# A change to a kernel

A Trainium2 kernel in Tile for eight cores. Each change is traced through the code before it is run; then its result is given, and at the end why.

## The inputs

From the reference program:

~~~python
D_MODEL = 1024
BATCH = 1
SEQ = 1024
DEPTH = 2
HEAD_DIM = 64
N_DIFF_HEADS = 6
DIFF_QK_DIM = HEAD_DIM // 2
N_GQA_HEADS = 6
N_GQA_KV_HEADS = 2
GQA_GROUP = N_GQA_HEADS // N_GQA_KV_HEADS
N_MEM_HEADS = 4
N_MEM = 256
GRID_W = 64
Q_BLOCK = 128
ROPE_THETA = 10000.0
NORM_EPS = 1e-6
DIFF_W = N_DIFF_HEADS * HEAD_DIM
GQA_W = N_GQA_HEADS * HEAD_DIM
GQA_KV_W = N_GQA_KV_HEADS * HEAD_DIM
MEM_W = N_MEM_HEADS * HEAD_DIM
D_MIX = DIFF_W + GQA_W + MEM_W
IN_SIZES = [DIFF_W, DIFF_W, DIFF_W, DIFF_W, GQA_W, GQA_KV_W, GQA_KV_W, GQA_W, MEM_W, MEM_W]
D_IN = sum(IN_SIZES)
IN_OFFSETS = [int(v) for v in np.cumsum(IN_SIZES)[:-1]]
kernel_name = "hybrid_diffattn_axialgqa_memxattn_encoder"
_drawn_inputs = setup_float32
def setup_float32(seed: int = 0) -> dict:
    key = jax.random.key(0)
    ks = jax.random.split(key, 14)
    f32 = jnp.float32
    n = jax.random.normal
    return {
        "x": n(ks[0], (BATCH, SEQ, D_MODEL), f32),
        "mem": n(ks[1], (BATCH, N_MEM, D_MODEL), f32),
        "pre_norm": 1.0 + 0.02 * n(ks[2], (DEPTH, D_MODEL), f32),
        "w_in": n(ks[3], (DEPTH, D_MODEL, D_IN), f32) * D_MODEL ** -0.5,
        "diff_lambda": 0.1 * n(ks[4], (DEPTH, 4, DIFF_QK_DIM), f32),
        "diff_subln": 1.0 + 0.02 * n(ks[5], (DEPTH, HEAD_DIM), f32),
        "gqa_q_norm": 1.0 + 0.02 * n(ks[6], (DEPTH, HEAD_DIM), f32),
        "gqa_k_norm": 1.0 + 0.02 * n(ks[7], (DEPTH, HEAD_DIM), f32),
        "mem_norm": 1.0 + 0.02 * n(ks[8], (DEPTH, D_MODEL), f32),
        "w_mem_kv": n(ks[9], (DEPTH, D_MODEL, 2 * MEM_W), f32) * D_MODEL ** -0.5,
        "w_out": n(ks[10], (DEPTH, D_MIX, D_MODEL), f32) * D_MIX ** -0.5,
        "post_norm": 1.0 + 0.02 * n(ks[11], (DEPTH, D_MODEL), f32),
    }
def setup_float32(seed=0):
    import zlib
    import numpy as np
    out = dict(_drawn_inputs(seed))
    spreads = {}
    factors = {'gqa_q_norm': 8.0,
     'gqa_k_norm': 8.0,
     'mem_norm': 8.0,
     'diff_lambda': 4.883,
     'diff_subln': 8.0}
    for name, (base, spread) in spreads.items():
        noise = np.random.default_rng([zlib.crc32(name.encode()), seed]).standard_normal(out[name].shape)
        drawn = base * np.exp(spread * noise) if base else spread * noise
        out[name] = __import__('jax').numpy.asarray(drawn.astype(out[name].dtype))
    for name, factor in factors.items():
        out[name] = (out[name] * factor).astype(out[name].dtype)
    return out
def setup_inputs():
    return {k: jnp.asarray(v).astype(jnp.bfloat16) for k, v in setup_float32(0).items()}
~~~

## The kernel

This version passes the check below. Parts that the changes do not touch are left out, as marked.

~~~python
import math
from contextlib import ExitStack
import numpy as np
import concourse.bass as bass
from concourse import mybir
F32 = mybir.dt.float32
BF = mybir.dt.bfloat16
FP16 = mybir.dt.float16
AF = mybir.ActivationFunctionType
ALU = mybir.AluOpType
AX = mybir.AxisListType
GROUPS = [list(range(8))]
EPS = 1e-6
DW = 384 + 390
GW = 256 + 130
MW = 260
BIG, TINY = 1e30, 1e-20
# ... lines 18 to 24 left out
def _tables():
    t = np.arange(1024)
    inv = 10000.0 ** (-np.arange(0, 32, 2, dtype=np.float64) / 32)
    def cs(pos):
        a = pos[:, None] * inv[None, :]
        return np.cos(a), np.sin(a)
    lc, ls = cs(t)
    rc, rs = cs(t // 64)
    cc, s_c = cs(t % 64)
# ... lines 34 to 36 left out
def kernel(tc, ins, outs):
    nc = tc.nc
    out = outs[0]
    V, S, P, T = nc.vector, nc.scalar, nc.gpsimd, nc.tensor
    def bc(ap, axis, n):
        a = ap.unsqueeze(axis)
        shape = list(a.shape)
        shape[axis] = n
        return a.to_broadcast(shape)
    table = nc.inline_tensor(_tables(), name="rope_table")
    eyes = nc.inline_tensor(np.eye(128, dtype=np.float16), name="eye_table")
    with ExitStack() as es:
        cp = es.enter_context(tc.sbuf_pool(name="consts", bufs=1))
        wp = es.enter_context(tc.sbuf_pool(name="weights", bufs=1))
        sb = es.enter_context(tc.sbuf_pool(name="work", bufs=2))
        pp = es.enter_context(tc.psum_pool(name="psum", bufs=1))
        ET = mybir.EngineType
        es.enter_context(tc.manual_schedule(engines={ET.PE, ET.Activation, ET.DVE, ET.SP}))
        def ps_s(dt=F32):
            return pp.tile([128, 512 if dt == F32 else 1024], dt, tag="s", bufs=3, name="ps_s")
        def ps_st():
            return pp.tile([128, 2, 512], F32, tag="st", bufs=2, name="ps_st")
        def ps_pv():
            return pp.tile([128, 512], F32, tag="pv", bufs=1, name="ps_pv")
        x0 = cp.tile([128, 1024], BF, name="x0")
# ... lines 62 to 64 left out
        gpre_r = cp.tile([16, 128], BF, name="gpre_r")
# ... lines 66 to 68 left out
        P.dma_start(out=rope[:], in_=table[bass.ds(pid * 128, 128), :])
# ... lines 70 to 80 left out
        def load_w(l, nm):
            lo, hi = cols[nm]
            t = wp.tile([128, 8, hi - lo], BF, tag="w" + nm, name="w" + nm)
            nc.sync.dma_start(out=t[:], in_=srcs[l][:, :, lo:hi])
            ws[l][nm] = t
        def load_wout(l):
            t = wp.tile([128, 8, 1024], BF, tag="wout", name="wout")
            nc.sync.dma_start(out=t[:], in_=ins["w_out"][l, :, :].rearrange("(k p) c -> p k c", p=128))
            wout.append(t)
        ws = [{}, {}]
        wout = []
        for nm in ("dk", "dv", "dq"):
            load_w(0, nm)
        gmem_r = cp.tile([8, 128], BF, name="gmem_r")
        nc.scalar.dma_start(out=gmem_r[:], in_=ins["mem_norm"][0, :].rearrange("(k p) -> k p", p=128))
        gkn = cp.tile([128, 2, 64], BF, name="gkn")
        nc.scalar.dma_start(out=gkn[:], in_=ins["gqa_k_norm"][:, :].partition_broadcast(128))
        gqn = cp.tile([128, 2, 64], BF, name="gqn")
        nc.scalar.dma_start(out=gqn[:], in_=ins["gqa_q_norm"][:, :].partition_broadcast(128))
        sln = cp.tile([128, 2, 64], BF, name="sln")
        nc.scalar.dma_start(out=sln[:], in_=ins["diff_subln"][:, :].partition_broadcast(128))
        dlm = cp.tile([128, 2, 4, 32], BF, name="dlm")
        nc.scalar.dma_start(out=dlm[:], in_=ins["diff_lambda"][:, :, :].partition_broadcast(128))
        load_w(0, "g")
        memt = cp.tile([128, 2, 1024], BF, name="memt")
        nc.sync.dma_start(out=memt[:], in_=ins["mem"][0, :, :].rearrange("(t p) d -> p t d", p=128))
        wmem = cp.tile([128, 8, 128], BF, name="wmem")
        gpost = cp.tile([128, 2, 1024], BF, name="gpost")
# ... lines 109 to 116 left out
        P.memset(mhalf[:], -0.5)
        pd_ = cp.tile([128, DW], FP16, name="pd_")
        pg_ = cp.tile([128, GW], FP16, name="pg_")
        P.memset(pd_[:, 384:], 1.0)
        qbd = cp.tile([128, 3, 4, 128], FP16, name="qbd")
        V.memset(qbd[:], 0.0)
        identb = cp.tile([128, 128], BF, name="identb")
        V.tensor_copy(identb[:], ident[:])
        def rsqrt(ss, n, scale, tag):
            a = sb.tile([128, n], F32, tag=tag + "a", name=tag + "a")
            P.tensor_scalar(a[:], ss, scale, EPS, ALU.mult, ALU.add)
            r = sb.tile([128, n], F32, tag=tag + "r", name=tag + "r")
            P.tensor_tensor(r[:], a[:], mhalf[:, :n], ALU.pow)
            return r
        gT = cp.tile([128, 16], F32, name="gT")
        pt = ps_s(BF)
        T.transpose(pt[:, :16], gpre_r[:], identb[:16, :16])
# ... lines 134 to 139 left out
        ones16 = cp.tile([128, 128], FP16, name="ones16")
        ones32 = cp.tile([1, 128], F32, name="ones32")
        qg = cp.tile([128, 6, 128], FP16, name="qg")
# ... lines 143 to 145 left out
        subg = cp.tile([128, 2, 64], F32, name="subg")
        neglam = cp.tile([128, 2], F32, name="neglam")
        def axial_tables(g, l, scale, nm):
# ... lines 149 to 151 left out
            P.tensor_scalar(gf[:], g[:, l, :], scale, 0.0, ALU.mult, ALU.add)
            P.tensor_tensor(c[:], acos, gf[:], ALU.mult)
# ... lines 154 to 156 left out
            P.tensor_tensor(s4[:, :, 0, :], a4[:, :, 0, :], g4[:, :, 1, :], ALU.mult)
            P.tensor_tensor(s4[:, :, 1, :], a4[:, :, 1, :], g4[:, :, 0, :], ALU.mult)
            return c, s
        big = cp.tile([128, 8 * (DW + GW)], FP16, name="big")
        dall = big[:, 0 : 8 * DW].rearrange("p (r f) -> p r f", r=8)
        gall = big[:, 8 * DW :].rearrange("p (r f) -> p r f", r=8)
        mall = cp.tile([128, 8, MW], FP16, name="mall")
        junk = cp.tile([128, 1024], FP16, name="junk")
        fin = cp.tile([128, 4, 8, 256], BF, name="fin")
        class Exchange:
# ... lines 167 to 173 left out
            def send(self, i, src):
                self.incs[i] = self.c.remote_dma_broadcast_einops(
                    self.dsts[i], src, remote_sem=self.c.sems[i], repeat="R p f -> S p R f"
                )
            def wait(self, i):
                self.c.wait_inc(self.c.sems[i], self.incs[i], acquire=[self.dsts[i]])
            def close(self):
                self.stack.close()
        def proj(hT, w):
            p = ps_s()
            n = w.shape[2]
            for k in range(8):
                T.matmul(p[:, 0:n], lhsT=hT[:, k, :], rhs=w[:, k, :], start=(k == 0), stop=(k == 7))
            return p
        def rope_lin(xs, nb, o):
            x4 = xs.rearrange("p (b t d) -> p b t d", b=nb, t=2)
            t1 = sb.tile([128, nb, 32], FP16, tag="r1", name="r1")
            t2 = sb.tile([128, nb, 2, 16], FP16, tag="r2", name="r2")
            V.tensor_tensor(t1[:], xs.rearrange("p (b d) -> p b d", b=nb), bc(lcos[:], 1, nb), ALU.mult)
            V.tensor_tensor(t2[:, :, 0, :], x4[:, :, 1, :], bc(lsin[:, 0:16], 1, nb), ALU.mult)
            V.tensor_tensor(t2[:, :, 1, :], x4[:, :, 0, :], bc(lsin[:, 16:32], 1, nb), ALU.mult)
            V.tensor_tensor(o, t1[:].rearrange("p b d -> p (b d)"), t2[:].rearrange("p b t d -> p (b t d)"), ALU.add)
        def rope_axial_a(xs, nh, tab, tag):
# ... lines 197 to 199 left out
            V.tensor_tensor(sq[:], x3, x3, ALU.mult)
            ss = sb.tile([128, nh], F32, tag="hss", name="hss")
            V.tensor_reduce(ss[:], sq[:], AX.X, ALU.add)
            r = rsqrt(ss[:], nh, 1.0 / 64, "h" + tag)
            t1 = sb.tile([128, nh, 64], FP16, tag="r1", name="r1")
            t2 = sb.tile([128, nh, 2, 2, 16], FP16, tag="r2", name="r2")
            x5 = xs.rearrange("p (h b t d) -> p h b t d", h=nh, b=2, t=2)
            s4 = s[:].rearrange("p (b t d) -> p b t d", b=2, t=2)
            V.tensor_tensor(t1[:], x3, bc(c[:], 1, nh), ALU.mult)
            for t in range(2):
                V.tensor_tensor(t2[:, :, :, t, :], x5[:, :, :, 1 - t, :], bc(s4[:, :, t, :], 1, nh), ALU.mult)
            t3 = sb.tile([128, nh, 64], FP16, tag="r3", name="r3")
            V.tensor_tensor(t3[:], t1[:], t2[:].rearrange("p h b t d -> p h (b t d)"), ALU.add)
            return t3, r
        def rope_axial_b(tr, o):
            V.tensor_tensor(o, tr[0][:], bc(tr[1][:], 2, 64), ALU.mult)
        def flip(src, cuts, dt=FP16):
            p = ps_s(dt)
            for i, (lo, hi) in enumerate(cuts):
                T.transpose(p[0 : hi - lo, i * 128 : (i + 1) * 128], src[:, lo:hi], ident[:])
            return p
# ... lines 221 to 225 left out
        def mem_norms():
            ss = cp.tile([128, 2], F32, name="mss")
            for t in range(2):
                S.activation(junk[:], memt[:, t, :], AF.Square, accum_out=ss[:, t : t + 1])
            r = rsqrt(ss[:], 2, 1.0 / 1024, "mr")
            pt = ps_s(BF)
            T.transpose(pt[:, :8], gmem_r[:], identb[:8, :8])
            V.tensor_copy(gM[:], pt[:, :8])
            for t in range(2):
                V.tensor_scalar(mn[:, t, :], memt[:, t, :], r[:, t : t + 1], None, ALU.mult)
        def mem_flip(t, half):
            p = flip(mn[:, t, half * 512 : half * 512 + 512], G128)
            V.tensor_tensor(
                hm[:, t, half * 4 : half * 4 + 4, :],
                p[:, 0:512].rearrange("p (k t) -> p k t", k=4),
                bc(gM[:, 4 * half : 4 + 4 * half], 2, 128),
                ALU.mult,
            )
        def mem_proj():
            p = ps_s()
            for t in range(2):
                for k in range(8):
                    T.matmul(
# ... lines 249 to 254 left out
            S.copy(
# ... lines 256 to 258 left out
            P.tensor_scalar(pm[:], vm[:], rope[:, 193:194], 0.0, ALU.mult, ALU.add)
            pk = ps_s()
            for k in range(8):
                T.matmul(pk[:, 0:256], lhsT=wmem[:, k, :], rhs=hm[:, :, k, :], start=(k == 0), stop=(k == 7))
            V.scalar_tensor_tensor(pm[:, 0:256], pk[:, 0:256], rope[:, 192:193], pm[:, 0:256], ALU.mult, ALU.add)
            A.x.send(2, pm[:])
        class Layer:
            pass
        def begin(L, l, xt, idt, dt):
# ... lines 268 to 270 left out
            S.activation(junk[:], xt[:], AF.Square, accum_out=ss[:])
            L.hT = sb.tile([128, 8, 128], FP16, tag="hT", bufs=1, name="hT")
            for half in range(2):
                p = ps_s(dt)
                for j in range(4):
                    k = half * 4 + j
                    T.transpose(p[:, j * 128 : (j + 1) * 128], xt[:, k * 128 : (k + 1) * 128], idt[:])
                V.tensor_tensor(
                    L.hT[:, half * 4 : half * 4 + 4, :],
                    p[:, 0:512].rearrange("p (k t) -> p k t", k=4),
                    bc(gT[:, 8 * l + 4 * half : 8 * l + 4 * half + 4], 2, 128),
                    ALU.mult,
                )
# ... lines 284 to 290 stand in the diff
            L.od = sb.tile([128, 12, 65], F32, tag="od", bufs=1, name="od")
        def diff_kv_1(L):
            p = proj(L.hT, L.w["dk"])
            xdk = sb.tile([128, 384], FP16, tag="xdk", name="xdk")
            S.activation(xdk[:], p[:, 0:384], AF.Copy, scale=L.rstd[:])
            L.kd = sb.tile([128, 384], FP16, tag="kd", name="kd")
            rope_lin(xdk[:], 12, L.kd[:])
        def diff_kv_2(L):
            p = proj(L.hT, L.w["dv"])
            S.activation(
                pd_[:, 384:].rearrange("p (h d) -> p h d", h=6)[:, :, 0:64],
                p[:, 0:384].rearrange("p (h d) -> p h d", h=6),
# ... lines 303 to 305 left out
        def diff_kv_3(L):
            p = flip(L.kd, G128[:3])
            V.tensor_copy(pd_[:, 0:384], p[:, 0:384])
            L.x.send(0, pd_[:])
        def diff_q_1(L):
            p = proj(L.hT, L.w["dq"])
            xdq = sb.tile([128, 384], FP16, tag="xdk", name="xdq")
            S.activation(xdq[:], p[:, 0:384], AF.Copy, scale=L.rstd[:])
            L.qd = sb.tile([128, 384], FP16, tag="kd", name="qd")
            rope_lin(xdq[:], 12, L.qd[:])
        def diff_q_2(L):
            p = flip(L.qd, G128[:3])
            for j in range(4):
                (V.tensor_copy if j % 2 else S.copy)(
                    qbd[32 * j : 32 * j + 32, :, j, :],
                    p[32 * j : 32 * j + 32, 0:384].rearrange("p (g q) -> p g q", g=3),
                )
        def gqa_kv_1(L):
            p = proj(L.hT, L.w["g"])
            xk = sb.tile([128, 128], FP16, tag="xk", name="xk")
            S.activation(xk[:], p[:, 0:128], AF.Copy, scale=L.rstd[:])
            S.activation(
# ... lines 328 to 336 left out
        def gqa_kv_3(L):
            p = flip(L.kg, G64[:2])
            V.tensor_copy(pg_[0:64, 0:256], p[0:64, 0:256])
            L.x.send(1, pg_[:])
        def gqa_q_1(L):
            p = proj(L.hT, L.w["gq"])
            xgq = sb.tile([128, 384], FP16, tag="xgq", name="xgq")
            S.activation(xgq[:], p[:, 0:384], AF.Copy, scale=L.rstd[:])
            L.gq = sb.tile([128, 384], FP16, tag="gq", name="gq")
            L.qr = rope_axial_a(xgq[:], 6, tabs[L.l][0], "q")
        def gqa_q_2(L):
            rope_axial_b(L.qr, L.gq[:].rearrange("p (h d) -> p h d", h=6))
# ... lines 349 to 358 stand in the diff
            S.activation(L.xmq[:], p[:, 0:256], AF.Copy, scale=L.rstd[:])
            gating(L, p[:, 256:512], 768, 1024)
        def mem_q_2(L):
            p = flip(L.xmq, G128[:2])
            for j in range(2):
                V.tensor_copy(
                    qm[64 * j : 64 * j + 64, :, j, :],
                    p[64 * j : 64 * j + 64, 0:256].rearrange("p (h q) -> p h q", h=2),
# ... lines 367 to 375 stand in the diff
        def values(po, pe, kt2, n, v):
            for u in range(2):
                kt = 2 * kt2 + u
                for j in range(n):
                    T.matmul(
                        po[:, j * 65 : (j + 1) * 65],
                        lhsT=pe[:, u, j * 128 : (j + 1) * 128],
                        rhs=v(kt, j),
                        start=(kt == 0 and j == 0),
                        stop=(kt == 7 and j == n - 1),
                        skip_group_check=True,
                    )
        def diff_values(g):
            return lambda kt, j: dall[:, kt, 384 + (2 * g + j // 2) * 65 : 384 + (2 * g + j // 2) * 65 + 65]
        def diff_attention(L, groups, filler):
            steps = [(g, kt2) for g in groups for kt2 in range(4)]
            pes, pos = {}, {}
            def scores(g, kt2):
                st = ps_st()
                for u in range(2):
                    T.matmul(
                        st[:, u, :],
                        lhsT=dall[:, 2 * kt2 + u, g * 128 : (g + 1) * 128],
                        rhs=qbd[:, g, :, :],
                        start=True,
                        stop=True,
                    )
                pe = sb.tile([128, 2, 512], BF, tag="pe", bufs=4, name="pe")
                S.activation(pe[:], st[:], AF.Exp, scale=32.0**-0.5)
                pes[g, kt2] = pe
            scores(*steps[0])
            for i, (g, kt2) in enumerate(steps):
                if i + 1 < len(steps):
                    scores(*steps[i + 1])
                if filler:
                    filler.pop(0)()
                if kt2 == 0:
                    pos[g] = ps_pv()
                values(pos[g], pes[g, kt2], kt2, 4, diff_values(g))
                if kt2 == 3:
# ... lines 416 to 422 stand in the diff
            rl = sb.tile([128, 6], F32, tag="rl", bufs=1, name="rl")
# ... lines 424 to 466 stand in the diff
                        V.tensor_reduce(mx[:, j, hf : hf + 1], p[:], AX.X, ALU.max)
                nmf = sb.tile([128, 4], F32, tag="nmf", bufs=1, name="nmf")
                V.tensor_reduce(nmf[:], mx[:], AX.X, ALU.max, negate=True)
                p = ps_s()
                for j in range(4):
                    T.matmul(
                        p[0:1, j * 128 : (j + 1) * 128], lhsT=nmf[:, j : j + 1], rhs=ident32[:], start=True, stop=True
# ... lines 474 to 480 stand in the diff
                        T.matmul(
                            st[:, u, :], lhsT=ones32[:], rhs=nrf[:], start=True, stop=False, skip_group_check=True
# ... lines 483 to 499 stand in the diff
                p = ps_s()
                for j in range(2):
                    T.matmul(
                        p[:, j * 256 : (j + 1) * 256],
                        lhsT=qm[:, hp, j, :],
                        rhs=mall[:, 4 * L.l + hp, 0:256],
                        start=True,
                        stop=True,
                    )
                V.tensor_reduce(
                    L.nmm[:, 2 * hp : 2 * hp + 2], p[:].rearrange("p (h m) -> p h m", h=2), AX.X, ALU.max, negate=True
                )
        def mem_row(L):
            p = ps_s()
            for h in range(4):
                T.matmul(
                    p[0:1, h * 128 : (h + 1) * 128], lhsT=L.nmm[:, h : h + 1], rhs=ident[:], start=True, stop=True
                )
            L.nrow = sb.tile([1, 512], FP16, tag="nrow", name="nrow")
            S.copy(L.nrow[:], p[0:1, :])
        def mem_scores(L):
            st = ps_st()
            for t in range(2):
                T.matmul(st[:, t, :], lhsT=ones16[0:1, :], rhs=L.nrow[:], start=True, stop=False, skip_group_check=True)
                for hp in range(2):
                    T.matmul(
                        st[:, t, hp * 256 : (hp + 1) * 256],
                        lhsT=mall[:, 4 * L.l + hp, t * 128 : (t + 1) * 128],
                        rhs=qm[:, hp, :, :],
                        start=False,
                        stop=True,
                        skip_group_check=True,
                    )
            L.pem = sb.tile([128, 2, 512], FP16, tag="pem", bufs=1, name="pem")
            S.activation(L.pem[:], st[:], AF.Exp, scale=0.125)
        def mem_values(L):
            po = ps_s()
            for h in range(4):
                for t in range(2):
                    c0 = t * 130 + (h % 2) * 65
                    T.matmul(
                        po[:, h * 65 : (h + 1) * 65],
                        lhsT=L.pem[:, t, h * 128 : (h + 1) * 128],
                        rhs=mall[:, 4 * L.l + 2 + h // 2, c0 : c0 + 65],
                        start=(t == 0),
                        stop=(t == 1),
                    )
            o4 = po[:, 0:260].rearrange("p (h d) -> p h d", h=4)
            rc = sb.tile([128, 4], F32, tag="rc", name="rc")
            V.reciprocal(rc[:], o4[:, :, 64])
            on = sb.tile([128, 4, 64], FP16, tag="on", name="on")
            V.tensor_tensor(on[:], o4[:, :, 0:64], bc(rc[:], 2, 64), ALU.mult)
            P.tensor_tensor(
                L.mixed[:, 768:1024], on[:].rearrange("p h d -> p (h d)"), L.gate[:, 768:1024], ALU.mult
            )
        def gqa_max_steps(L):
            L.mx = [sb.tile([128, 3, 2], F32, tag=f"mx{kv}", name=f"mx{kv}") for kv in range(2)]
            L.nm = [sb.tile([128, 3], FP16, tag=f"nm{kv}", name=f"nm{kv}") for kv in range(2)]
            def step(kv, j, hf):
                def f():
# ... lines 560 to 567 stand in the diff
                    V.tensor_reduce(L.mx[kv][:, j, hf : hf + 1], p[:], AX.X, ALU.max)
                    if j == 2 and hf == 1:
                        V.tensor_reduce(L.nm[kv][:], L.mx[kv][:], AX.X, ALU.max, negate=True)
                return f
            return [step(kv, j, hf) for kv in range(2) for j in range(3) for hf in range(2)]
        def gqa_row(L, kv):
            p = ps_s()
            for j in range(3):
                T.matmul(
                    p[64:65, j * 128 : (j + 1) * 128], lhsT=L.nm[kv][:, j : j + 1], rhs=ident[:], start=True, stop=True
                )
            S.copy(qg[64:65, 3 * kv : 3 * kv + 3, :], p[64:65, 0:384].rearrange("p (n q) -> p n q", n=3))
        def gqa_attention(L, filler):
            steps = [(kv, kt2) for kv in range(2) for kt2 in range(4)]
            pes, pos = {}, {}
            def scores(kv, kt2):
                st = ps_st()
                for u in range(2):
                    T.matmul(
                        st[:, u, 0:384],
                        lhsT=gall[:, 2 * kt2 + u, kv * 128 : (kv + 1) * 128],
                        rhs=qg[:, 3 * kv : 3 * kv + 3, :],
                        start=True,
                        stop=True,
                    )
                pe = sb.tile([128, 2, 384], FP16, tag="pe", bufs=4, name="pe")
                S.activation(pe[:], st[:, :, 0:384], AF.Exp)
                pes[kv, kt2] = pe
            scores(*steps[0])
            for i, (kv, kt2) in enumerate(steps):
                if i + 1 < len(steps):
                    scores(*steps[i + 1])
                if filler:
                    filler.pop(0)()
                if kt2 == 0:
                    pos[kv] = ps_pv()
                values(
                    pos[kv], pes[kv, kt2], kt2, 3, lambda kt, j: gall[:, kt, 256 + kv * 65 : 256 + kv * 65 + 65]
                )
                if kt2 == 3:
                    o3 = pos[kv][:, 0:195].rearrange("p (h d) -> p h d", h=3)
                    rg = sb.tile([128, 3], F32, tag="rg", name="rg")
                    V.reciprocal(rg[:], o3[:, :, 64])
                    for j in range(3):
                        c0 = 384 + (3 * kv + j) * 64
                        V.scalar_tensor_tensor(
                            L.mixed[:, c0 : c0 + 64],
                            o3[:, j, 0:64],
                            rg[:, j : j + 1],
                            L.gate[:, c0 : c0 + 64],
                            ALU.mult,
                            ALU.mult,
                        )
        def fallback(L):
            _, (bad,) = nc.values_load_multi_w_load_instructions(
                L.badi[0:1, 0:1], engines=[ET.PE, ET.Activation, ET.DVE, ET.Pool, ET.SP], min_val=0, max_val=256
# ... lines 624 to 663 stand in the diff
            xn = sb.tile([128, 1024], FP16 if l == 0 else BF, tag=f"xn{l}", bufs=1, name=f"xn{l}")
            npc = 2 if l == 0 else 4
            wd = 1024 // npc
            for q in range(npc):
                cs = slice(q * wd, (q + 1) * wd)
                V.scalar_tensor_tensor(xn[:, cs], yg[:, cs], ry[:], L.xt[:, cs], ALU.mult, ALU.add)
            L.xn = xn
        A = Layer()
        A.x = Exchange([dall, gall, mall[:]])
        begin(A, 0, x0, identb, BF)
        V.tensor_copy(lcos[:], rope[:, 0:32])
        V.tensor_copy(lsin[:], rope[:, 32:64])
        P.memset(pg_[:], 1.0)
        P.memset(vm[:], 1.0)
        tabs = [[None, axial_tables(gkn, 0, 1.0, "k")], [None, None]]
        diff_kv_1(A)
        diff_kv_2(A)
        diff_kv_3(A)
        hold_loads(pd_[0:1, 0:2])
        nc.sync.dma_start(out=wmem[:], in_=ins["w_mem_kv"][0, :, :].rearrange("(k p) c -> p k c", p=128))
        diff_q_1(A)
        gqa_kv_1(A)
        diff_q_2(A)
        gqa_kv_2(A)
        gqa_kv_3(A)
# ... lines 689 to 698 left out
        nc.sync.dma_start(out=gpost[:], in_=ins["post_norm"][:, :].partition_broadcast(128))
        V.memset(ones16[:], 1.0)
        mem_norms()
        V.memset(qg[:], 0.0)
        V.memset(qm[:], 0.0)
        tabs[0][0] = axial_tables(gqn, 0, 0.125, "q")
        P.memset(ones32[:], 1.0)
        P.tensor_copy(ident32[:], ident[:])
        lprod = cp.tile([128, 2, 2, 32], F32, name="lprod")
        P.tensor_tensor(lprod[:], dlm[:, :, 0::2, :], dlm[:, :, 1::2, :], ALU.mult)
        lsum = cp.tile([128, 4], F32, name="lsum")
        lexp = cp.tile([128, 4], F32, name="lexp")
        def lambdas():
            V.tensor_reduce(lsum[:], lprod[:].rearrange("p a b c -> p (a b) c"), AX.X, ALU.add)
            S.activation(lexp[:], lsum[:], AF.Exp)
            for l in range(2):
                li = 0.8 - 0.6 * math.exp(-0.3 * l)
                P.tensor_scalar(subg[:, l, :], sln[:, l, :], 1.0 - li, 0.0, ALU.mult, ALU.add)
                P.tensor_tensor(
                    neglam[:, l : l + 1], lexp[:, 2 * l + 1 : 2 * l + 2], lexp[:, 2 * l : 2 * l + 1], ALU.subtract
                )
                P.tensor_scalar(neglam[:, l : l + 1], neglam[:, l : l + 1], -li, 0.0, ALU.add, ALU.add)
        mem_flip(0, 0)
# ... lines 722 to 727 stand in the diff
            [
                lambda: mem_flip(1, 0),
                lambda: mem_flip(1, 1),
                lambda: mem_proj(),
                lambda: lambdas(),
                lambda: gqa_q_1(A),
# ... lines 734 to 800 stand in the diff
            B.x.send(2 + q, xt[:, q * 256 : (q + 1) * 256])
        for q in range(4):
            B.x.wait(2 + q)
        B.x.close()
        for q in range(4):
            nc.sync.dma_start(out=ov[:, :, q * 256 : (q + 1) * 256], in_=fin[:, q, :, :])
~~~

## The check

Each version is built for the chip and then run in the instruction-level simulator with its race detector on. The run must end, and the outputs must be finite and agree with the reference within bounds. A version can fail by a data race, a semaphore race, a deadlock, NaN or inf, wrong values, a read of memory that it has not written, or a refusal by the build. The simulator fills memory that was never written with NaN and refuses most reads of bytes that still belong to an earlier tile. Tile gives a tile its slot at its first write; tiles of one tag take their slots in the order in which the code first writes them, while other ready work may be reordered; a deadlock over slots is found when the kernel is built.

## Change 1, to the kernel above

~~~diff
--- before.py
+++ after.py
@@ -284,7 +284,7 @@
             L.rstd = rsqrt(ss[:], 1, 1.0 / 1024, "rx")
             L.half_r = sb.tile([128, 1], F32, tag="half_r", name="half_r")
             P.tensor_scalar(L.half_r[:], L.rstd[:], 0.5, 0.0, ALU.mult, ALU.add)
-            L.raw = sb.tile([128, 1024], FP16, tag="raw", bufs=1, name="raw")
+            L.raw = sb.tile([128, 1024], F32, tag="raw", bufs=1, name="raw")
             L.th = sb.tile([128, 1024], FP16, tag="th", bufs=1, name="th")
             L.gate = sb.tile([128, 1024], FP16, tag="gate", bufs=1, name="gate")
             L.mixed = sb.tile([128, 1024], FP16, tag="mixed", bufs=1, name="mixed")
@@ -349,10 +349,19 @@
         def gqa_q_3(L):
             p = flip(L.gq, G64)
             V.tensor_copy(qg[0:64, :, :], p[0:64, 0:768].rearrange("p (h q) -> p h q", h=6))
-        def gating(L, p, lo, hi):
+        def gating(L, p, lo, hi, g=None):
             S.activation(L.th[:, lo:hi], p, AF.Tanh, scale=L.half_r[:])
-            V.tensor_scalar(L.raw[:, lo:hi], p, L.half_r[:], None, ALU.mult)
-            V.scalar_tensor_tensor(L.gate[:, lo:hi], L.th[:, lo:hi], 1.0, L.raw[:, lo:hi], ALU.add, ALU.mult)
+            V.scalar_tensor_tensor(L.raw[:, lo:hi], L.th[:, lo:hi], 1.0, p, ALU.add, ALU.mult)
+            if g is None:
+                P.tensor_scalar(L.gate[:, lo:hi], L.raw[:, lo:hi], L.half_r[:], 0.0, ALU.mult, ALU.add)
+            else:
+                P.tensor_scalar(L.raw[:, lo:hi], L.raw[:, lo:hi], L.half_r[:], 0.0, ALU.mult, ALU.add)
+                P.tensor_tensor(
+                    L.gate[:, lo:hi].rearrange("p (h d) -> p h d", h=6),
+                    L.raw[:, lo:hi].rearrange("p (h d) -> p h d", h=6),
+                    g,
+                    ALU.mult,
+                )
         def mem_q_1(L):
             p = proj(L.hT, L.w["m"])
             L.xmq = sb.tile([128, 256], FP16, tag="xmq", name="xmq")
@@ -367,9 +376,7 @@
                 )
         def diff_gate(L):
             p = proj(L.hT, L.w["dg"])
-            gating(L, p[:, 0:384], 0, 384)
-            g6 = L.gate[:, 0:384].rearrange("p (h d) -> p h d", h=6)
-            P.tensor_tensor(g6, g6, bc(subg[:, L.l, :], 1, 6), ALU.mult)
+            gating(L, p[:, 0:384], 0, 384, bc(subg[:, L.l, :], 1, 6))
         def gqa_gate(L):
             p = proj(L.hT, L.w["gg"])
             gating(L, p[:, 0:384], 384, 768)
@@ -416,7 +423,7 @@
                     V.tensor_copy(
                         L.od[:, 4 * g : 4 * g + 4, :], pos[g][:, 0:260].rearrange("p (j d) -> p j d", j=4)
                     )
-        def diff_finish(L):
+        def diff_finish_1(L):
             rd = sb.tile([128, 12], F32, tag="rd", bufs=1, name="rd")
             V.reciprocal(rd[:], L.od[:, :, 64])
             L.rd = rd
@@ -424,43 +431,47 @@
             r2 = rd[:].rearrange("p (h t) -> p h t", t=2)
             V.tensor_scalar(rl[:], r2[:, :, 1], neglam[:, L.l : L.l + 1], None, ALU.mult)
             o5 = L.od[:].rearrange("p (h t) d -> p h t d", t=2)
-            d1 = sb.tile([128, 6, 64], F32, tag="d1", bufs=1, name="d1")
+            L.d1 = sb.tile([128, 6, 64], F32, tag="d1", bufs=1, name="d1")
             d2 = sb.tile([128, 6, 64], F32, tag="d2", bufs=1, name="d2")
-            V.tensor_tensor(d1[:], o5[:, :, 0, 0:64], bc(r2[:, :, 0], 2, 64), ALU.mult)
             P.tensor_tensor(d2[:], o5[:, :, 1, 0:64], bc(rl[:], 2, 64), ALU.mult)
-            V.tensor_tensor(d1[:], d1[:], d2[:], ALU.add)
-            V.tensor_tensor(d2[:], d1[:], d1[:], ALU.mult)
+            V.tensor_tensor(L.d1[:], o5[:, :, 0, 0:64], bc(r2[:, :, 0], 2, 64), ALU.mult)
+            L.d2 = d2
+        def diff_finish_2(L):
+            V.tensor_tensor(L.d1[:], L.d1[:], L.d2[:], ALU.add)
+            V.tensor_tensor(L.d2[:], L.d1[:], L.d1[:], ALU.mult)
             ssd = sb.tile([128, 6], F32, tag="ssd", bufs=1, name="ssd")
-            V.tensor_reduce(ssd[:], d2[:], AX.X, ALU.add)
-            rr = rsqrt(ssd[:], 6, 1.0 / 64, "d")
+            V.tensor_reduce(ssd[:], L.d2[:], AX.X, ALU.add)
+            L.rr = rsqrt(ssd[:], 6, 1.0 / 64, "d")
             g6 = L.gate[:, 0:384].rearrange("p (h d) -> p h d", h=6)
-            V.tensor_tensor(d1[:], d1[:], g6, ALU.mult)
+            V.tensor_tensor(L.d1[:], L.d1[:], g6, ALU.mult)
+        def diff_finish_3(L):
             V.tensor_tensor(
-                L.mixed[:, 0:384].rearrange("p (h d) -> p h d", h=6), d1[:], bc(rr[:], 2, 64), ALU.mult
+                L.mixed[:, 0:384].rearrange("p (h d) -> p h d", h=6), L.d1[:], bc(L.rr[:], 2, 64), ALU.mult
             )
-        def diff_check(L):
+        def diff_check_1(L):
             ext = sb.tile([128, 2], F32, tag="ext", name="ext")
             V.tensor_reduce(ext[:, 0:1], L.od[:, :, 64], AX.X, ALU.max)
             V.tensor_reduce(ext[:, 1:2], L.rd[:], AX.X, ALU.max)
-            bad16 = sb.tile([128, 2], FP16, tag="bad16", name="bad16")
-            V.tensor_scalar(bad16[:, 0:1], ext[:, 0:1], BIG, None, ALU.is_gt)
-            V.tensor_scalar(bad16[:, 1:2], ext[:, 1:2], 1.0 / TINY, None, ALU.is_gt)
+            L.bad16 = sb.tile([128, 2], FP16, tag="bad16", name="bad16")
+            V.tensor_scalar(L.bad16[:, 0:1], ext[:, 0:1], BIG, None, ALU.is_gt)
+            V.tensor_scalar(L.bad16[:, 1:2], ext[:, 1:2], 1.0 / TINY, None, ALU.is_gt)
+        def diff_check_2(L):
             p = ps_s()
-            T.matmul(p[0:1, 0:2], lhsT=ones16[:, 0:1], rhs=bad16[:], start=True, stop=True)
+            T.matmul(p[0:1, 0:2], lhsT=ones16[:, 0:1], rhs=L.bad16[:], start=True, stop=True)
             badf = sb.tile([1, 1], F32, tag="badf", name="badf")
             V.tensor_reduce(badf[:], p[0:1, 0:2], AX.X, ALU.add)
             L.badi = sb.tile([1, 1], mybir.dt.int32, tag="badi", name="badi")
             V.tensor_copy(L.badi[:], badf[:])
         def diff_exact(L):
-            for g in range(3):
+            with tc.For_i(0, 3, 1) as g:
                 mx = sb.tile([128, 4, 2], F32, tag="mxf", bufs=1, name="mxf")
                 for j in range(4):
                     for hf in range(2):
                         p = ps_s()
                         T.matmul(
                             p[:],
-                            lhsT=qbd[:, g, j, :],
-                            rhs=dall[:, 4 * hf : 4 * hf + 4, g * 128 : (g + 1) * 128],
+                            lhsT=qbd[:, bass.ds(g, 1), j, :].rearrange("p a q -> p (a q)"),
+                            rhs=dall[:, 4 * hf : 4 * hf + 4, bass.ds(g * 128, 128)],
                             start=True,
                             stop=True,
                         )
@@ -474,7 +485,7 @@
                     )
                 nrf = sb.tile([1, 512], F32, tag="nrf", bufs=1, name="nrf")
                 S.copy(nrf[:], p[0:1, :])
-                po = ps_pv()
+                po = ps_s()
                 for kt2 in range(4):
                     st = ps_st()
                     for u in range(2):
@@ -483,17 +494,23 @@
                         )
                         T.matmul(
                             st[:, u, :],
-                            lhsT=dall[:, 2 * kt2 + u, g * 128 : (g + 1) * 128],
-                            rhs=qbd[:, g, :, :],
+                            lhsT=dall[:, 2 * kt2 + u, bass.ds(g * 128, 128)],
+                            rhs=qbd[:, bass.ds(g, 1), :, :],
                             start=False,
                             stop=True,
                             skip_group_check=True,
                         )
                     pe = sb.tile([128, 2, 512], BF, tag="pe", bufs=4, name="pe")
                     S.activation(pe[:], st[:], AF.Exp, scale=32.0**-0.5)
-                    values(po, pe, kt2, 4, diff_values(g))
-                V.tensor_copy(L.od[:, 4 * g : 4 * g + 4, :], po[:, 0:260].rearrange("p (j d) -> p j d", j=4))
-            diff_finish(L)
+                    values(
+                        po, pe, kt2, 4, lambda kt, j: dall[:, kt, bass.ds(384 + 65 * (j // 2) + g * 130, 65)]
+                    )
+                V.tensor_copy(
+                    L.od[:, bass.ds(g * 4, 4), :], po[:, 0:260].rearrange("p (j d) -> p j d", j=4)
+                )
+            diff_finish_1(L)
+            diff_finish_2(L)
+            diff_finish_3(L)
         def mem_max(L):
             L.nmm = sb.tile([128, 4], FP16, tag="nmm", name="nmm")
             for hp in range(2):
@@ -560,8 +577,8 @@
                     p = ps_s()
                     T.matmul(
                         p[:],
-                        lhsT=qg[0:64, 3 * kv + j, :],
-                        rhs=gall[0:64, 4 * hf : 4 * hf + 4, kv * 128 : (kv + 1) * 128],
+                        lhsT=qg[:, 3 * kv + j, :],
+                        rhs=gall[:, 4 * hf : 4 * hf + 4, kv * 128 : (kv + 1) * 128],
                         start=True,
                         stop=True,
                     )
@@ -624,40 +641,42 @@
             )
             with tc.If(bad > 0, preferred_fallthrough_block=False):
                 diff_exact(L)
+            mix_begin(L)
+        order = [0, 1, 2, 3, 6, 7, 4, 5]
+        def mix_begin(L):
+            L.mT = sb.tile([128, 8, 128], FP16, tag="mT", bufs=1, name="mT")
+        def mix_turn(L, lo, hi):
+            p = flip(L.mixed, [(k * 128, (k + 1) * 128) for k in order[lo:hi]])
+            n = (hi - lo) // 2
+            for i, eng in ((0, S.copy), (1, V.tensor_copy)):
+                eng(
+                    L.mT[:, lo + n * i : lo + n * i + n, :],
+                    p[:, 128 * n * i : 128 * n * (i + 1)].rearrange("p (k t) -> p k t", k=n),
+                )
+        def mix_mm(L, hf, lo, hi):
+            if lo == 0 and hf == 0:
+                L.yps = [ps_s(), ps_s()]
+            for i in range(lo, hi):
+                T.matmul(
+                    L.yps[hf][:],
+                    lhsT=L.mT[:, i, :],
+                    rhs=wout[L.l][:, order[i], hf * 512 : (hf + 1) * 512],
+                    start=(i == 0),
+                    stop=(i == 7),
+                    skip_group_check=True,
+                )
         def out_proj(L):
             l = L.l
-            mT = sb.tile([128, 8, 128], FP16, tag="mT", bufs=1, name="mT")
-            order = [6, 7, 0, 1, 2, 3, 4, 5]
-            def turn(q):
-                p = flip(L.mixed, [(k * 128, (k + 1) * 128) for k in order[4 * q : 4 * q + 4]])
-                for i, eng in ((0, S.copy), (1, V.tensor_copy)):
-                    eng(
-                        mT[:, 4 * q + 2 * i : 4 * q + 2 * i + 2, :],
-                        p[:, 256 * i : 256 * i + 256].rearrange("p (k t) -> p k t", k=2),
-                    )
-            yps = [ps_s(), ps_s()]
-            def mm(hf, lo, hi):
-                for i in range(lo, hi):
-                    T.matmul(
-                        yps[hf][:],
-                        lhsT=mT[:, i, :],
-                        rhs=wout[l][:, order[i], hf * 512 : (hf + 1) * 512],
-                        start=(i == 0),
-                        stop=(i == 7),
-                        skip_group_check=True,
-                    )
-            turn(0)
-            turn(1)
+            mix_turn(L, 6, 8)
             sy = sb.tile([128, 2], F32, tag="sy", name="sy")
             yg = sb.tile([128, 1024], F32, tag="yg", bufs=1, name="yg")
-            def half(hf):
+            mix_mm(L, 0, 6, 8)
+            S.activation(junk[:, 0:512], L.yps[0][:], AF.Square, accum_out=sy[:, 0:1])
+            mix_mm(L, 1, 6, 8)
+            S.activation(junk[:, 512:1024], L.yps[1][:], AF.Square, accum_out=sy[:, 1:2])
+            for hf in range(2):
                 cs = slice(hf * 512, (hf + 1) * 512)
-                S.activation(junk[:, 0:512], yps[hf][:], AF.Square, accum_out=sy[:, hf : hf + 1])
-                V.tensor_tensor(yg[:, cs], yps[hf][:], gpost[:, l, cs], ALU.mult)
-            mm(0, 0, 8)
-            half(0)
-            mm(1, 0, 8)
-            half(1)
+                V.tensor_tensor(yg[:, cs], L.yps[hf][:], gpost[:, l, cs], ALU.mult)
             sy1 = sb.tile([128, 1], F32, tag="sy1", name="sy1")
             P.tensor_tensor(sy1[:], sy[:, 0:1], sy[:, 1:2], ALU.add)
             ry = rsqrt(sy1[:], 1, 1.0 / 1024, "ry")
@@ -722,6 +741,7 @@
         mem_flip(0, 1)
         A.x.wait(0)
         steps = gqa_max_steps(A)
+        take = lambda n: [steps.pop(0)() for _ in range(n)]
         diff_attention(
             A,
             [0, 1, 2],
@@ -734,67 +754,75 @@
                 lambda: mem_q_1(A),
                 lambda: gqa_q_2(A),
                 lambda: (gqa_q_3(A), A.x.wait(1)),
-                lambda: (mem_q_2(A), steps.pop(0)()),
-                lambda: (steps.pop(0)(), steps.pop(0)()),
-                lambda: (diff_gate(A), steps.pop(0)()),
-                lambda: (gqa_gate(A), steps.pop(0)(), steps.pop(0)()),
+                lambda: (mem_q_2(A), take(1)),
+                lambda: (diff_gate(A), take(1)),
+                lambda: (gqa_gate(A), take(1)),
+                lambda: take(2),
             ],
         )
-        gqa_row(A, 0)
+        take(1)
         tabs[1] = [axial_tables(gqn, 1, 0.125, "q"), axial_tables(gkn, 1, 1.0, "k")]
         for nm in ("dk", "dv", "dq", "g", "gq", "m", "dg", "gg"):
             load_w(1, nm)
+        def second_half(L):
+            diff_finish_1(L)
+            diff_check_1(L)
+            gqa_row(L, 0)
+            gqa_attention(
+                L,
+                [
+                    lambda: take(2),
+                    lambda: (take(len(steps)), diff_check_2(L)),
+                    lambda: (gqa_row(L, 1), diff_finish_2(L)),
+                    lambda: (mem_max(L), diff_finish_3(L)),
+                    lambda: (fallback(L), mem_row(L)),
+                    lambda: (mix_turn(L, 0, 4), mem_scores(L)),
+                    lambda: (mem_values(L), mix_mm(L, 0, 0, 4)),
+                    lambda: (mix_mm(L, 1, 0, 4), mix_turn(L, 4, 6)),
+                ],
+            )
+            mix_mm(L, 0, 4, 6)
+            mix_mm(L, 1, 4, 6)
+            out_proj(L)
         A.x.wait(2)
-        gqa_attention(
-            A,
-            [
-                lambda: (steps.pop(0)(), steps.pop(0)(), steps.pop(0)()),
-                lambda: (steps.pop(0)(), steps.pop(0)(), steps.pop(0)()),
-                lambda: gqa_row(A, 1),
-                lambda: mem_max(A),
-                lambda: mem_row(A),
-                lambda: mem_scores(A),
-                lambda: diff_finish(A),
-                lambda: mem_values(A),
-            ],
-        )
-        diff_check(A)
+        second_half(A)
         A.x.close()
-        fallback(A)
-        out_proj(A)
         load_wout(1)
         B = Layer()
         B.x = Exchange([dall, gall] + [fin[:, q, :, :] for q in range(4)])
         begin(B, 1, A.xn, ident, FP16)
+        P.memset(qg[64:65, :, :], 0.0)
         diff_kv_1(B)
         diff_kv_2(B)
         diff_kv_3(B)
         diff_q_1(B)
         gqa_kv_1(B)
         diff_q_2(B)
-        mem_q_1(B)
+        gqa_q_1(B)
         gqa_kv_2(B)
         gqa_kv_3(B)
-        gqa_q_1(B)
-        mem_q_2(B)
-        mem_max(B)
-        diff_gate(B)
         gqa_q_2(B)
-        mem_row(B)
-        gqa_gate(B)
-        gqa_q_3(B)
-        mem_scores(B)
-        mem_values(B)
+        B.x.wait(0)
         steps = gqa_max_steps(B)
-        B.x.wait(0)
-        B.x.wait(1)
-        diff_attention(B, [0, 1, 2], [steps.pop(0) for _ in range(12)])
-        gqa_row(B, 0)
-        gqa_row(B, 1)
-        diff_finish(B)
-        gqa_attention(B, [lambda: diff_check(B)])
-        fallback(B)
-        out_proj(B)
+        diff_attention(
+            B,
+            [0, 1, 2],
+            [
+                lambda: mem_q_1(B),
+                lambda: gqa_q_3(B),
+                lambda: diff_gate(B),
+                lambda: (mem_q_2(B), B.x.wait(1)),
+                lambda: take(1),
+                lambda: take(1),
+                lambda: gqa_gate(B),
+                lambda: take(1),
+                lambda: take(1),
+                lambda: take(1),
+                lambda: take(1),
+                lambda: take(1),
+            ],
+        )
+        second_half(B)
         xt = B.xn
         ov = out[0, :, :].rearrange("(r p) d -> p r d", p=128)
         for q in range(4):
~~~

### Trace

1. Hunks in order.
 - `L.raw`: FP16 to F32, tag `raw`, bufs=1, 2 KiB more per partition.
 - `gating`: new formula, optional `g`; Pool takes the last multiplies; `diff_gate` passes `bc(subg...)`.
 - `diff_finish` and `diff_check`: split into parts; `L.d1`, `L.d2`, `L.rr`, `L.bad16` carry state.
 - `diff_exact`: python loop becomes `tc.For_i(0, 3, 1)`, dynamic `bass.ds` indices, `po` moves from tag `pv` to tag `s`.
 - `gqa_max_steps`: `qg[0:64]`/`gall[0:64]` become all 128 partitions.
 - `fallback`/`out_proj`: `mix_begin`, `mix_turn`, `mix_mm`, new `order`, `L.yps` held longer.
 - Drivers: `take`, `second_half`, moved waits and closes, `P.memset(qg[64:65, :, :], 0.0)`, new filler lists for A and B.

2. `raw` and `gating`. Before: gate = (th+1)·(p·half_r). After: `V.scalar_tensor_tensor(L.raw..., L.th..., 1.0, p, ALU.add, ALU.mult)` gives (th+1)·p, then Pool multiplies by `half_r`. The value is the same. Only `p` is in PSUM, so VectorE has one PSUM tensor input; the Trainium skill's PSUM page allows at most one. Pool reads `raw`, `half_r`, `subg` and writes `gate`, all SBUF, so the rule that GpSimd cannot touch PSUM holds. `P.tensor_scalar` with a `[128,1]` pointer plus immediate 0.0 has the shape of `P.tensor_scalar(pm[:], vm[:], rope[:,193:194], 0.0, ...)`. With `g`, the shapes are 384 = 6×64 on all three operands. ACT and DVE both read `p`, but Tile serializes same-bank access of two engines.

3. Is `subg` written before `diff_gate` reads it? `lambdas()` is A's fourth filler and writes both layers; `diff_gate(A)` is the tenth. Closed.

4. Filler counts for A. Printed entries: `mem_flip(1,0)`, `mem_flip(1,1)`, `mem_proj`, `lambdas`, `gqa_q_1`, then `mem_q_1`, `gqa_q_2`, `(gqa_q_3, wait(1))`, `(mem_q_2, take 1)`, `(diff_gate, take 1)`, `(gqa_gate, take 1)`, `take(2)`: 12 for 3×4 steps. Takes total 5; `take(1)` after makes 6, which are exactly the kv=0 steps. `L.nm[0]` is written in the sixth (j=2, hf=1), so `gqa_row(L, 0)` reads written bytes. Fillers 0 and 1 of `gqa_attention` take 2 and 4: total 12. `gqa_row(L, 1)` is in filler 2; `scores(1,0)` is issued at i=3 before filler 3. Correct order.

5. Filler counts for B: `mem_q_1`, `gqa_q_3`, `diff_gate`, `(mem_q_2, wait(1))`, take, take, `gqa_gate`, then five takes: 12 entries, 7 takes. Then 2 and `len(steps)`=3: 12. `take` looks `steps` up when called, so the rebinding `steps = gqa_max_steps(B)` is seen. The first take follows `gqa_q_3(B)` and `B.x.wait(1)`.

6. Does the full-partition maximum pick up stale rows? Row 64 of `qg` holds the negated maximum once `gqa_row` writes it; `gall` rows 64 to 127 of the key columns are 1.0 from `P.memset(pg_[:], 1.0)`, because `V.tensor_copy(pg_[0:64, 0:256]...)` leaves them. Rows 65 to 127 of `qg` are 0 from `V.memset(qg[:], 0.0)`. In A, kv=0 steps run before `gqa_row(A,0)`, which writes heads 0 to 2 only; kv=1 steps use heads 3 to 5, row 64 still 0. So the added terms are 0·1. In B, row 64 would hold A's values, and `P.memset(qg[64:65, :, :], 0.0)` clears all six heads after `begin(B)`. Pool is outside the manual list, but Tile orders the memset after A's score matmuls and before B's maxima by access history. No row is left unwritten.

7. Mixed-column timing against the new `order = [0,1,2,3,6,7,4,5]`. `mix_turn(L,0,4)` at filler 5 reads columns 0 to 511: 0 to 383 from `diff_finish_3` (filler 3) or the fallback (filler 4), 384 to 511 from kv=0, written at the end of i=3 (columns 384 to 575). `mix_turn(L,4,6)` at filler 7 reads 768 to 1023, from `mem_values` at filler 6. `mix_turn(L,6,8)` reads 512 to 767 in `out_proj`, after i=7 wrote 576 to 767. Half sizes: n=2 gives `p[0:256]`, `p[256:512]`; n=1 gives `p[0:128]`, `p[128:256]` into `mT` 4 and 5, then 6 and 7. `mix_mm` pairs `mT[:, i]` with `order[i]`, so all eight chunks are summed once per half.

8. PSUM banks: `s` 3, `st` 4, `pv` 1, total 8. Do the held `yps` starve tag `s`? First writes: `mem_values` po (slot a), yps[0] (b), yps[1] (c), then the flip for 4 to 6 needs a, freed once DVE has read po. The flip for 6 to 8 needs that slot again, freed by `S.copy` and `V.tensor_copy` issued earlier. yps[0] and yps[1] are released by the `yg` multiplies; `begin(B)` comes after. No cycle. Each yps has its own bank, with start only at i=0, so no other group's start clears its bits.

9. The fallback now sits inside `gqa_attention` at filler 4 (i=4). Live there: `pe` for steps 4 and 5, two of four slots. `diff_exact` writes four `pe` tiles in turn; the slots come from a free pool, so two remain, each freed by `values`. `st` tiles have already been read by their exponentials. Tag `pv`: pos[0] was read at i=3 and pos[1] is first written after the filler; `po = ps_s()` avoids that bank altogether. `d1`, `d2`, `rd`, `rl` with bufs=1: the first set is last read by `diff_finish_3` in filler 3 and by the checks before. No slot is held across the branch by something the branch needs.

10. Dynamic indices: `384 + 65 * (j // 2) + g * 130` equals the old `384 + (2g + j//2)·65`; at g=2, j=3 the end is 384+65+260+65 = 774 = DW. `g * 128` ends at 384; `L.od` at g*4+4 = 12. The rearrange `p a q -> p (a q)` merges a dim of one. All five engines load `bad`, so the loop's all-engine barrier is met by every engine. With lengths-sum limits 1e30 and 1e20 the printed inputs give no sign of taking this branch. Whether the builder accepts the loop inside the branch is not printed.

11. Split finish: `diff_finish_1` writes `rd`, `d1`, `d2`; `diff_check_1` reads `L.rd` and `L.od` next; `diff_check_2` at filler 1 writes `L.badi` before filler 4 reads it. `L.rr` is set in `diff_finish_2` before `_3`. `neglam` is from `lambdas`.

12. Exchanges. `A.x.wait(2)` precedes `second_half(A)`, so `mem_max` reads landed `mall`. `A.x.close()` now follows the fallback; B's fallback already ran with its exchange open. The constructor that releases `dall` and `gall` to peers is left out; it is still called after every A read in program order. `load_w(1, ...)` still follows every layer-0 projection.

13. B's moved `gqa_q_1` sits between `gqa_kv_1` and `gqa_kv_2`. If the key path holds one `r3` tile, the query takes the second of two, and `gqa_kv_2` consumes the first before anything else asks. `qm` for B is written after A's reads; `mall` rows 4 to 7 arrived in A.

14. `out_proj`: the Squares write `junk[:, 0:512]` and `junk[:, 512:1024]`, in bounds of 1024, and fill both columns of `sy` before the Pool sum. `yg` halves are each written before `xn`.

15. Nothing traced fails. The riskiest new access is the read of `qg` row 64 in B's maxima, closed by `P.memset(qg[64:65, :, :], 0.0)`. The remaining doubt is the build of a dynamic loop inside the branch. The forecast is a pass.

Verdict before the run: it passes the check (chance of passing: 83 in 100).

### Result

The version deadlocked.

~~~text
concourse.bass_interp.DeadlockException: Deadlock detected!
Tile pe_907 (needed by I-854, BassTileConditionalBlock from kernel.py::642) is waiting for a slot of tag 'pe' (without tag= or offset=, a tile's tag is its name) of pool 'work' (bufs=4); only 2 of that tag's slots are held (by pe_812, pe_838), but this control-flow block can't start until as many are free as its body uses.
If the tiles on a line above must be live at the same time, raise bufs= for their tag or give some of them another tag.
Core 0, ins I-983, InstMatmult from kernel.py::532 deadlocked waiting for instruction I-909, InstMatmult from kernel.py::387 to start in instruction I-983
Core 0, ins I-983, InstMatmult from kernel.py::532 deadlocked waiting for instruction I-854, BassTileConditionalBlock from kernel.py::642 to start in instruction I-983
Core 0, ins I-984, InstMatmult from kernel.py::532 deadlocked waiting for instruction I-909, InstMatmult from kernel.py::387 to start in instruction I-984
Core 0, ins I-984, InstMatmult from kernel.py::532 deadlocked waiting for instruction I-983, InstMatmult from kernel.py::532 to start in instruction I-984
Core 0, ins I-985, InstMatmult from kernel.py::532 deadlocked waiting for instruction I-984, InstMatmult from kernel.py::532 to start in instruction I-985
Core 0, ins I-986, InstMatmult from kernel.py::532 deadlocked waiting for instruction I-983, InstMatmult from concourse/kerne
~~~

## Trying a fix

The message, cut at its end, says that the conditional block I-854 of `fallback` needs `pe_907` of tag `pe` (bufs=4), and that `pe_812` and `pe_838` hold two slots. At i=4 `gqa_attention` has issued the exponentials of steps 4 and 5, likely those two tiles; their `values` come after filler 4. The body in `diff_exact` names four `pe` tiles and must find its slots free before it starts, so the two left of step 9 do not suffice. The held slots are freed only by matmuls queued behind the block: a cycle. The line `lambda: (fallback(L), mem_row(L))` set it off, for both layers. The body needs slots that nothing holds across it. Tag `pem` has equal size and is first written at filler 5, so it is free here and costs no space.

~~~diff
--- before.py
+++ after.py
@@ -501,5 +501,5 @@
                             skip_group_check=True,
                         )
-                    pe = sb.tile([128, 2, 512], BF, tag="pe", bufs=4, name="pe")
+                    pe = sb.tile([128, 2, 512], BF, tag="pem", bufs=1, name="pex")
                     S.activation(pe[:], st[:], AF.Exp, scale=32.0**-0.5)
                     values(
~~~

Neither layer holds `pem` at filler 4: `mem_scores` writes it later, and A's `mem_values` has read it long before B. Inside the body each exponential waits for the previous `values`, which precedes it in program order, so one slot suffices. Tags `s` and `st` are read out before the block, and `pv` is not used by it. SBUF does not grow. The remaining risk is a fault that the deadlock hid, in the dynamic loop or in the held `yps`; a pass is likelier. Chance of passing: 80 in 100.

The patched version passed the check.

The pass confirms that the body's share of tag `pe` closed the cycle. It does not show that the branch was taken, and the patched version was not run on a chip. The patch cures the fault and keeps the whole change. It costs no order inside the fallback: in PE's written order each exponential already waits for the `values` before it. Raising `bufs=` of `pe`, which the message also offers, was not tried.

## Why change 1 failed

The rule is the message's own: a control-flow block cannot start until as many slots of a tag are free as its body uses. It counts for the block as a whole, since an If is scheduled as one unit. Before the change `fallback(A)` stood after `gqa_attention` had returned, where no `pe` tile had a reader left behind the block.

On a chip. The build stops while the instructions are being ordered, so no program exists and nothing reaches a chip.

The trace in hindsight. Step 9 went wrong. It counted correctly, "two of four slots", then closed with "the slots come from a free pool, so two remain, each freed by `values`". That assumes that the body takes slots one at a time, as straight-line code would.

The same step's "No slot is held across the branch by something the branch needs" contradicts its own count. The printed order shows it: `scores(*steps[i + 1])`, then `filler.pop(0)()`, then `values(...)`.

Step 15 put the remaining doubt on the dynamic loop in the branch, but the patched version keeps that loop and passes. The counts in steps 4, 5, 7 and 8 hold when recounted.

To carry over. When a conditional block is moved into the middle of a pipelined loop, list each tag its body uses and count the slots still held by tiles whose last reader comes after the block. All the slots that the body takes for tiles first written in it must be free before it starts, not one at a time. The count stops at the tag's `bufs=`: the patched body writes its four tiles in turn into the one slot of `pem`, and that slot is all it needs of the tag.
